# A change to a kernel

A Trainium2 kernel in raw Bass. Each change is traced through the code before it is run; then its result is given, and at the end why.

## The inputs

From the reference program:

~~~python
D_MODEL = 1024
BATCH = 1
SEQ = 256
DEPTH = 1
HEAD_DIM = 64
N_Q_HEADS = 8
N_KV_HEADS = 2
Q_PER_KV = N_Q_HEADS // N_KV_HEADS
ATTN_WIDTH = N_Q_HEADS * HEAD_DIM
KV_WIDTH = N_KV_HEADS * HEAD_DIM
WINDOW = 128
ATTN_BLOCK = WINDOW
ROPE_THETA = 10000.0
CONV_WIDTH = D_MODEL - ATTN_WIDTH
CONV_K = 3
IN_PROJ_WIDTH = ATTN_WIDTH + 2 * KV_WIDTH + 3 * CONV_WIDTH
SPLITS = (ATTN_WIDTH, ATTN_WIDTH + KV_WIDTH, ATTN_WIDTH + 2 * KV_WIDTH,
          ATTN_WIDTH + 2 * KV_WIDTH + CONV_WIDTH, ATTN_WIDTH + 2 * KV_WIDTH + 2 * CONV_WIDTH)
PEER_HEADS = 8
PEER_KEYS = 128
PEER_EXPERTS = PEER_KEYS * PEER_KEYS
PEER_TOPK = 16
PEER_QDIM = 256
PEER_HALF = PEER_QDIM // 2
PEER_CHUNK = 128
N_MOD = 6
EPS = 1e-6
NEG = -1e30
N_META = 16
S5_WIDTH = D_MODEL // 2
S5_GROUP = 16
S5_GROUPS = S5_WIDTH // S5_GROUP
S5_STATE = 64
DT_MIN = 1e-3
DT_MAX = 1e-1
M_HEADS = 4
M_DK = D_MODEL // 8
M_DV = D_MODEL // 4
M_QK_WIDTH = M_HEADS * M_DK
M_V_WIDTH = M_HEADS * M_DV
M_CHUNK = 64
def setup_inputs(seed=0):
    out = dict(first_inputs(seed))
    for name, value in second_inputs(seed + 1).items():
        if name != "x":
            out[name + "_2"] = value
    return out
def setup_inputs(seed=0):
    import zlib
    import numpy as np
    out = dict(_drawn_inputs(seed))
    spreads = {}
    factors = {'norm1_g': 6.857,
     'q_norm_g': 8.0,
     'k_norm_g': 8.0,
     'sinks': 64.0,
     'attn_out_g': 8.0,
     'conv_out_g': 8.0,
     'norm2_g': 8.0,
     'peer_wq': 3.906,
     'peer_subkeys': 3.933,
     'peer_u': 4.337,
     'peer_v': 3.873,
     'qk_conv_b_2': 8.0,
     's5_lambda_re_2': 64.0,
     's5_lambda_im_2': 58.248,
     's5_log_dt_2': 60.952,
     's5_b_re_2': 64.0,
     's5_b_im_2': 64.0,
     's5_c_re_2': 64.0,
     's5_c_im_2': 64.0,
     'm_norm_g_2': 7.803,
     'ln1_b_2': 2.681,
     'b_up_2': 4.607,
     'ln2_b_2': 2.759}
    for name, (base, spread) in spreads.items():
        noise = np.random.default_rng([zlib.crc32(name.encode()), seed]).standard_normal(out[name].shape)
        drawn = base * np.exp(spread * noise) if base else spread * noise
        out[name] = __import__('jax').numpy.asarray(drawn.astype(out[name].dtype))
    for name, factor in factors.items():
        out[name] = (out[name] * factor).astype(out[name].dtype)
    return out
~~~

## The kernel

This version passes the check below. Parts that the changes do not touch are left out, as marked.

~~~python
from contextlib import ExitStack
import math
import numpy as np
import concourse.bass as bass
from concourse import mybir
ALU = mybir.AluOpType
ACT = mybir.ActivationFunctionType
F32 = mybir.dt.float32
U32 = mybir.dt.uint32
I32 = mybir.dt.int32
X = mybir.AxisListType.X
P = 128
D = 1024
KD = D // P
SEQ = 256
TT = SEQ // P
META = 16
# ... lines 18 to 30 left out
HP = 2 * HEADS
S5G, S5H, S5P = 32, 16, 64
SI = S5G * S5P // P
MH, DK, DV = 4, 128, 256
# ... lines 35 to 45 left out
STEPS = 8
WINOGRAD = 7
PRODUCT_BANK = {1: 0, 2: 1, 3: 2, 5: 3, 7: 4, 6: 5, 4: 6}
LAST_BANK = 7
UP_PLACE = {1: (0, 0), 6: (0, 1), 2: (1, 0), 5: (1, 1), 3: (2, 0), 7: (2, 1), 4: (3, 0)}
UP_BANKS = 4
# ... lines 52 to 72 stand in the diff
PACK_AT, PACK_W = {}, 0
for _name, _w in PACK:
    PACK_AT[_name] = (PACK_W, PACK_W + _w)
    PACK_W += _w
U0, Q0, K0, V0, O0, IF0, GS0, GM0 = 0, 512, 1024, 1536, 2560, 3584, 3592, 4616
def plan():
    chunks, groups, lasts = [], [], []
    def add(name, w, c, n, k0=0, kt=KD, gs=(), last=None):
        chunks.append((name, w, k0, kt, c, n))
        groups.append(list(gs))
        lasts.append(last or (gs[-1] if gs else None))
    def ada(lo, hi, summed=True):
        for i in range(lo, hi):
# ... lines 86 to 101 left out
    ada(6, 8, summed=False)
# ... lines 103 to 112 left out
    by_tile = [(nm + str(t), m) for t in range(TT) for nm in ("u", "q2", "k2") for m in range(4)]
    for nm, c in (("u", U0), ("q2", Q0), ("k2", K0)):
# ... lines 115 to 141 left out
for _i, _nm in enumerate(("u1", "q21", "k21")):
    LAST_USE[LAST_ADA + 1 + _i] = (_nm, 3)
NARROW = {("wq", _i): (0, 1) for _i in range(8, HP)}
NARROW.update({("wqb", _i): (0, 1) for _i in range(8)})
NARROW.update({("ada", _i): (0, 1) for _i in (10, 11)})
NARROW.update({("wqa", _i): (2, 3) for _i in range(4)})
NARROW.update({("ada", 2): (0, 0), ("ada", 0): (1, 1), ("ada", 3): (6, 6), ("ada", 1): (7, 7)})
# ... lines 149 to 155 stand in the diff
    for _g in _gs:
        if _g in NARROW:
            _bank = NARROW[_g][_g[1] % 2]
        else:
            _bank = _next % ACC
# ... lines 161 to 183 stand in the diff
            return ctx.enter_context(nc.sbuf_tensor(name, shape, dt))
        def sem(name):
            return ctx.enter_context(nc.semaphore(name))
        def over(ap, axis, n):
            ap = ap.unsqueeze(axis)
            shape = list(ap.shape)
# ... lines 190 to 194 left out
        hbuf = sb("hbuf", [P, TT, D])
        modr = sb("modr", [P, 6 * D])
        wk = sb("work", [P, 8704])
        G = sb("gathered", [P, GW * D])
        vec = sb("vectors", [P, 4 * D])
        pack = sb("pack", [P, PACK_W])
        ident = sb("ident", [P, P])
# ... lines 202 to 226 left out
        psum = ctx.enter_context(nc.psum_tensor("psum", [P, 8, 512], F32))
# ... lines 228 to 233 left out
        S = G[:, 3848:4872].rearrange("p (j k) -> p j k", j=QPK)
# ... lines 235 to 242 left out
        def query_part(k, lo, hi):
            if k < 2:
                return spare_u[:, 512 * k + lo:512 * k + hi]
            if k < 4:
                return hbuf[:, 0, 512 * (k - 2) + lo:512 * (k - 2) + hi]
            if k < 6:
                return vec[:, 2816 + 512 * (k - 4) + lo:2816 + 512 * (k - 4) + hi]
            if k < 7:
                return vec[:, 2048 + lo:2048 + hi]
            if hi <= 256:
                return rope_t[:, :, :, :].rearrange("p a t n -> p (a t n)")[:, lo:hi]
            return mask[:, :, :].rearrange("p b n -> p (b n)")[:, lo - 256:hi - 256]
# ... lines 255 to 260 left out
        ada_part = vec[:, 2816:3840].rearrange("p (s n) -> p s n", s=2)
        rp = wk[:, 2304:3584].rearrange("p (n a b) -> p n a b", n=2, b=HD // 2)
        A1, A2, attn_g = vec[:, 0:D], vec[:, D:2 * D], vec[:, 2 * D:2 * D + AW]
        qg, kg = vec[:, 2560:2624], vec[:, 2624:2688]
        sinks = vec[:, 2688:2696]
        shift1, scale1, gate1, shift2, scale2, gate2 = (modr[:, D * i:D * (i + 1)] for i in range(6))
# ... lines 267 to 281 left out
        rows = G[:, :].rearrange("p (s n) -> p s n", s=NU + NV)
        u_rows = rows[:, 0:NU, :]
        def v_row(e):
            k = V_AT[e]
            if k < NV:
# ... lines 287 to 293 stand in the diff
        xmeta = wk[0:META, 4096:5120]
        bc_raw = wk[:, 5120:6144].rearrange("p (s i h) -> p s i h", s=4, i=SI)
        bb = wk[:, 6144:7168].rearrange("p (s i h) -> p s i h", s=4, i=SI)
        bd = wk[:, 7168:8192].rearrange("p (s n) -> p s n", s=2)
# ... lines 298 to 306 left out
        turn_a = modr[:, 4248:4792].rearrange("p (s i n) -> p s i n", s=2, i=SI)
        bdT = modr[:, 0:1024].rearrange("p (s q n) -> p s q n", s=2, q=4)
        cd = modr[:, 1024:2048].rearrange("p (s i n) -> p s i n", s=2, i=SI)
        qk_in = modr[:, 2048:4248].rearrange("p (m n) -> p m n", m=8)
        gyT = uT[:, :, META:LEN]
        row_a = modr[0:MH, 4792:5608].rearrange("p (s n) -> p s n", s=3)
        meta_part = modr[:, 5632:6144]
# ... lines 314 to 320 left out
        num_banks = [psum[:, b:b + 2, 0:DV + 1] for b in (6, 4)]
        QW = 4 * LEN
        s5t = [wk[:, QW * i:QW * (i + 1)].rearrange("p (i n) -> p i n", i=4) for i in range(8)]
        PT = wk[:, 0:3072].rearrange("p (b h n) -> p b h n", b=3, h=MH)
# ... lines 325 to 327 left out
        m_norm, ln1_g, ln1_b = vec[:, 0:D], vec[:, D:2 * D], vec[:, 2 * D:3 * D]
        ln2_g, ln2_b = modr[:, 0:D], modr[:, D:2 * D]
# ... lines 330 to 333 left out
        up_first, up_common = (G[:, 11264 + 256 * _i:11520 + 256 * _i].rearrange("p (m n) -> p m n", m=2)
# ... lines 335 to 346 left out
        v_full = [sem(f"v_full{i}") for i in range(NV + 4 * RING)]
        S_ = {}
        def flag(name):
            if name not in S_:
                S_[name] = sem(name)
            return S_[name]
        def group_wait(eng, name, i):
            g = (name, i)
            eng.wait_ge(bank_full[GROUP_BANK[g]], GROUP_USE[g] + 1)
# ... lines 356 to 400 left out
        def read_wait(eng, name, i):
            g = (name, i)
            eng.wait_ge(bank_free[GROUP_BANK[g]], GROUP_USE[g] + 1)
        def summed_wait(eng, t):
            eng.wait_ge(flag("expert_summed"), EXPERTS * (t + 1))
        def tile_range(t):
            return (0 if t == 0 else META + P), META + (t + 1) * P
# ... lines 408 to 412 left out
        def _(sp):
            for c, (_, w, k0, kt, col, n) in enumerate(CHUNKS):
                b = BEFORE[c]
                if c == FRONT:
                    turn_wait(sp, "h1", 1, 1)
                    src = T[w].rearrange("(k p) n -> p k n", p=P)[:, :, col:col + n]
                    for lo, hi, part in ((0, 4, modr[:, 0:2 * D]), (4, 6, hbuf[:, 1, :]), (6, 8, vec[:, 0:D])):
                        sp.dma_start(part.rearrange("p (k n) -> p k n", n=n), src[:, lo:hi, :]).then_inc(
                            out_full, 16)
                    continue
                if c == LATE_QUERY:
                    sp.wait_ge(flag("conv_merged"), 2)
                    sp.wait_ge(flag("attn_normed"), 2)
                    group_wait(sp, "ada", 7)
                    src = T[w].rearrange("(k p) n -> p k n", p=P)[:, :, col:col + n]
                    for part, rows_ in ((spare_u[:, 0:D], src[:, 0:2, :]), (vec[:, 2816:3840], src[:, 4:6, :])):
                        sp.dma_start(part.rearrange("p (k n) -> p k n", n=n), rows_).then_inc(query_full, 16)
                    sp.dma_start(vec[:, 2048:2560], src[:, 6, :]).then_inc(query_full, 16)
# ... lines 431 to 434 left out
                    sp.dma_start(hbuf[:, 0, :].rearrange("p (k n) -> p k n", n=n), src[:, 2:4, :]).then_inc(
                        query_full, 16)
                    continue
                if b in LAST_USE:
# ... lines 439 to 441 left out
                    else:
                        group_wait(sp, name, i)
# ... lines 444 to 447 left out
                if c == LAST_ADA + 1:
                    turn_read_wait(sp, "sc", TT - 1, 3)
                    group_wait(sp, "ada", 11)
# ... lines 451 to 455 left out
                if c in (LAST_ADA + 1, LAST_ADA + 2):
                    sp.wait_ge(flag("expert_summed"), SPILL_DONE[SLOT[c]])
                if c == LAST_ADA + 3:
                    sp.wait_ge(flag("expert_summed"), TT * EXPERTS - LATE_LOAD)
# ... lines 460 to 462 left out
                if c == LAST_ADA + 4:
                    sp.wait_ge(flag("h0_ready"), TT)
                    for i, lo in ((0, V0), (1, O0), (2, GS0), (3, GM0)):
                        sp.dma_start(vec[:, D * i:D * (i + 1)], rowvec("b_in_2", lo, lo + D)).then_inc(
# ... lines 467 to 472 left out
        def _(pool):
# ... lines 474 to 506 left out
            def gather_u(e):
                r, k, slot = e // ROUTE, e % ROUTE, e % NU
# ... lines 509 to 515 left out
                ).then_inc(u_full[slot], 16)
            def gather_v(e):
                r, k, slot = e // ROUTE, e % ROUTE, V_AT[e]
                if V_BEFORE[e] is not None:
                    pool.wait_ge(flag("expert_summed"), V_BEFORE[e] + 1)
                elif slot >= NV:
# ... lines 522 to 524 left out
                    else:
                        group_wait(pool, *last)
# ... lines 527 to 533 left out
                ).then_inc(v_full[slot], 16)
            gather_u(0)
            for e in range(TT * EXPERTS):
                if e + 1 < TT * EXPERTS:
                    gather_u(e + 1)
                gather_v(e)
            for t in range(3):
                for n in range(2):
                    read_wait(pool, "v2", 3 * n + t)
            pool.wait_ge(flag("in_bias2"), 64)
            v_bias = vec[:, 0:D].rearrange("p (h n) -> p h n", h=MH)
# ... lines 545 to 547 left out
            for i, (nm, dst) in enumerate((("o2", otok), ("gs", gs), ("gm", gm))):
                for j in range(2 * TT):
                    read_wait(pool, nm, j)
                pool.tensor_tensor(dst, dst, over(vec[:, D * (i + 1):D * (i + 2)], 1, TT),
# ... lines 552 to 560 left out
        def _(pe):
            used = [0]
            w_out = [None, None]
            def begin_turn(*u):
# ... lines 565 to 574 stand in the diff
                        last = pe.transpose(bank[:, j * rows_:(j + 1) * rows_],
                                            src[:, k * P:(k + 1) * P], ident[0:rows_, 0:rows_])
                    last.then_inc(turned, 1)
            def next_chunk():
                c = used[0]
                used[0] += 1
                if c == FRONT:
                    pe.wait_ge(out_full, 48)
                    return lambda k, lo, hi: out_parts[k][:, lo:hi]
                if c == LATE_QUERY:
                    pe.wait_ge(query_full, 96)
                    return lambda k, lo, hi: query_part(k, lo, hi)
# ... lines 587 to 589 left out
                return lambda k, lo, hi: w[:, k, lo:hi]
            def group(name, i, lhs, rhs, kt, m, n, mid=None):
# ... lines 592 to 594 left out
                for k in range(kt):
                    last = pe.matmul(psum[0:m, bank, 0:n], lhs(k), rhs(k),
# ... lines 597 to 603 left out
            def by_feature(name, i, w, m, lo, hi):
                group(name, i, lambda k: w(k, m * P, (m + 1) * P), lambda k: featT[:, k, lo:hi],
                      KD, P, hi - lo)
            def ada(i, w=None):
                bank = begin_turn("ada", i, 0)
                row = i < 4
                if row:
                    pe.matmul(bank[0:32, :], ones[0:1, 0:32], modr[0:1, 512 * i:512 * (i + 1)],
                              start=True, stop=False)
                w = next_chunk() if w is None else w
# ... lines 614 to 626 left out
            def tile_by_tile(name, src, ready, products, turn=None, before=None):
# ... lines 628 to 634 left out
                for t in range(TT):
                    if t == 0:
                        tile(0)
                        if before:
                            pe.wait_ge(flag(before), 1)
# ... lines 640 to 648 left out
            def first_chunk(name, ready, nm):
# ... lines 650 to 652 left out
                for t in range(TT):
                    lo, hi = t * P, (t + 1) * P
# ... lines 655 to 716 left out
            def turn_rotated(t):
# ... lines 718 to 724 left out
                pe.transpose(bank[:, 0:P], qkr[:, t, AW:QKW], ident[:, :]).then_inc(turned, 1)
# ... lines 726 to 811 left out
            def second_out(ks):
# ... lines 813 to 818 left out
                if ks[-1] == 3:
# ... lines 820 to 836 left out
            transpose_tile("h2", 0, hbuf[:, 0, :], ready=(flag("h2_ready"), 1))
            turn_read_wait(pe, "h2", 0, 1)
            wq_w = {0: next_chunk()}
            for a in range(4):
                by_feature("wqa", a, wq_w[0], a, 0, P)
            pe.wait_ge(flag("in_sk"), 16)
            for a in range(4):
                read_wait(pe, "wqa", a)
# ... lines 845 to 850 left out
            for a in range(4, 8):
                by_feature("wqa", a, wq_w[1], a % 4, 0, P)
# ... lines 853 to 855 left out
            for a in range(4, 8):
                read_wait(pe, "wqa", a)
            score_step(1, 0)
            def sum_expert(e):
# ... lines 860 to 866 stand in the diff
            in2_chunks = {}
            def tile_columns(nm, t):
                if t == 0:
                    in2_chunks[nm] = next_chunk()
                lo, hi = tile_range(t)
                for m in range(4):
                    by_feature(nm + str(t), m, in2_chunks[nm], m, lo, hi)
            for e in range(EXPERTS):
                sum_expert(e)
                if e == TURN_H2:
                    transpose_tile("h2", 1, hbuf[:, 1, :], ready=(flag("h2_ready"), 2))
                if e == min(WQB_AT):
                    turn_read_wait(pe, "h2", 1, 1)
                if e in WQB_AT:
                    a = WQB_AT[e]
                    by_feature("wqb", a, wq_w[a // 4], a % 4, P, SEQ)
                if e in WQ_AT:
                    a = WQ_AT[e]
                    by_feature("wq", a, wq_w[a // 4], a % 4, 0, SEQ)
                for b, t in SCORE_AT.get(e, ()):
                    for a in range(4 * b, 4 * b + 4):
                        read_wait(pe, "wqb" if b < 2 else "wq", a)
                    score_step(b, t)
                if e in ADA_AT:
                    ada(ADA_AT[e])
# ... lines 892 to 894 left out
                if e - 4 in ADA_AT:
                    ada_sum(ADA_AT[e - 4])
                if e in LN0_AT:
                    i = LN0_AT[e]
                    bank = begin_turn("ln0", i, 0)
                    if i == 0:
# ... lines 901 to 923 stand in the diff
                for q in range(4):
                    last = pe.transpose(bank[:, q * P:(q + 1) * P], bd[:, c, q * P:(q + 1) * P],
                                        ident[:, :])
                last.then_inc(turned, 1)
            tile_columns("k2", 0)
            transpose_tile("h0", 1, hbuf[:, 1, :], ready=(flag("h0_ready"), 2))
            turn_read_wait(pe, "h0", 1, 1)
            def s5_in(q, i):
                if i == 0:
                    read_wait(pe, "u1", q)
# ... lines 934 to 940 left out
                for j in range(2):
                    lo = 32 * (2 * (i // 2) + j)
                    pe.matmul(psum[:, 6 + j, 0:LEN], bdT[lo:lo + 32, c, q, :], uT[lo:lo + 32, q, :],
                              start=True, stop=True).then_inc(flag("bu_full"), 1)
            def s5_out(q):
# ... lines 946 to 948 left out
                for i in range(4):
                    for c in range(2):
                        last = pe.matmul(psum[32 * i:32 * i + 32, 6, 0:SEQ], cd[:, c, 4 * q + i, :],
                                         s5t[2 + c][:, i, META:LEN], start=(c == 0), stop=(c == 1))
                last.then_inc(flag("y_full"), 1)
            lo1, hi1 = tile_range(1)
            for m in range(4):
                by_feature("u1", m, in2_chunks["u"], m, lo1, hi1)
            for m in range(4):
                s5_in(0, m)
                by_feature("q21", m, in2_chunks["q2"], m, lo1, hi1)
            for m in range(4):
                by_feature("k21", m, in2_chunks["k2"], m, lo1, hi1)
# ... lines 962 to 1041 left out
            for b in range(3):
                nr = META if b == 0 else P
                lo = 0 if b == 0 else META + (b - 1) * P
                for hh in range(2):
# ... lines 1046 to 1049 left out
                    first = P if b == 2 else 0
# ... lines 1051 to 1085 left out
            def up_products(n, w):
# ... lines 1087 to 1101 left out
                if n == 2:
                    for m in range(4):
                        read_wait(pe, "up", m)
                elif n > 2:
                    pe.wait_ge(flag("up_mixed"), 2 * (n - 2))
                for i, (bank, side) in UP_PLACE.items():
# ... lines 1108 to 1112 left out
                    for m in range(2):
                        at = 256 * side + P * m
# ... lines 1115 to 1157 left out
            for i, bank in enumerate((LAST_BANK, PRODUCT_BANK[1], PRODUCT_BANK[6], PRODUCT_BANK[2])):
                t, half = i // 2, i % 2
# ... lines 1160 to 1163 left out
                for k in range(4):
                    last = pe.matmul(psum[:, bank, :], ffT[:, 28 + k, t * P:(t + 1) * P],
                                     w(k, 512 * half, 512 * (half + 1)), start=(k == 0), stop=(k == 3))
                last.then_inc(flag("down_done"), 1)
        @block.scalar
        def _(act):
# ... lines 1170 to 1172 left out
            load(modr[0:1, 0:2 * D], T["ada_b"][0:2 * D].partition_broadcast(1), "in_mod")
# ... lines 1174 to 1192 left out
            def read_ada(i):
                at = ADA_ORDER.index(i)
                if at >= 2:
                    group_wait(act, "ada", ADA_ORDER[at - 2])
                read_turn(ada_part[:, ADA_ORDER.index(i) % 2, :], turn_bank("ada", i, 0), "ada", i, 0)
            act.wait_ge(flag("in_x"), 16)
            act.wait_ge(flag("consts"), 1)
            for t in range(TT):
                row_root(xres[:, t, :], t, junk_a, D, "n1_sd")
# ... lines 1202 to 1209 stand in the diff
                group_wait(act, name, i)
                src = bank_of(name, i)[0:m, 0:n]
                ins = act.activation(dst, src, func, **kw) if func else act.copy(dst, src)
                read_out(ins, name, i)
# ... lines 1214 to 1222 left out
            def head_roots(t):
                act.wait_ge(flag("qk_ss"), t + 1)
                at = slice(10 * t, 10 * t + 10)
                root(qrs[:, at], qss[:, at], HD, eps_c, "qk_sd")
# ... lines 1227 to 1234 left out
            load(modr[:, 2 * D:], rowvec("ada_b", 2 * D, 6 * D), "in_mod2")
# ... lines 1236 to 1281 left out
            def keep_rows(t):
                act.wait_ge(flag("h2_ready"), t + 1)
                act.copy(h2_rows[t], hbuf[:, t, :]).then_inc(flag("h2_kept"), 1)
# ... lines 1285 to 1297 left out
            to_features("h2", 0, 0)
# ... lines 1299 to 1315 left out
            def weigh_expert(e):
                r, k, col = e // ROUTE, e % ROUTE, e % TOPK
                act.wait_ge(flag("dot_ready"), e + 1)
                act.activation(gel[:, col:col + 1], dots[:, col:col + 1], ACT.Gelu_apprx_tanh)
                act.drain()
                if e in (0, TOPK) or (k == 0 and r):
                    act.wait_ge(flag("gate_ready"), route_step(e) + 1)
# ... lines 1323 to 1331 stand in the diff
                at = t if at is None else at
                act.activation(sd[0:rows_, t:t + 1], mv[0:rows_, at, 1:2], ACT.Sqrt,
                               bias=ln_eps_c[0:rows_, :]).then_inc(flag(name + "_sd"), 1)
            def read_columns(nm, t, m):
                lo, hi = tile_range(t)
                if nm == "u":
                    dst = uT[:, m, lo:hi]
                else:
                    dst = qk_in[:, (0 if nm == "q2" else 4) + m, 3 + lo:3 + hi]
                at = 4 * ("u", "q2", "k2").index(nm) + m
                group_wait(act, nm + str(t), m)
                read_out(act.activation(dst, bank_of(nm + str(t), m)[:, 0:hi - lo], ACT.Identity,
                                        bias=pk("b_uqk")[:, at:at + 1]), nm + str(t), m)
            for e in range(EXPERTS):
                weigh_expert(e)
                if e == TURN_H2 + 4:
                    to_features("h2", 1, P)
                if e - 1 in WQB_AT:
                    read_queries("wqb", WQB_AT[e - 1], 1)
                if e - 1 in WQ_AT:
                    a = WQ_AT[e - 1]
                    group_wait(act, "wq", a)
                    src = bank_of("wq", a)[:, 0:SEQ].rearrange("p (t n) -> p t n", t=TT)
                    read_out(act.copy(qpT[:, :, a, :], src), "wq", a)
                for b, t in SCORE_AT.get(e - 1, ()):
# ... lines 1357 to 1364 stand in the diff
                if e == 6:
                    softmax_exp(1)
                if e == 18:
                    softmax_exp(2)
                if e % ROUTE == 12 and e > ROUTE:
# ... lines 1370 to 1393 stand in the diff
                    act.activation(sinv, thk, ACT.Sin).then_inc(flag("s5_tab"), 1)
                if e == 117:
                    turn_tables()
            for c in range(2):
# ... lines 1398 to 1400 left out
            for m in range(4):
                read_columns("k2", 0, m)
            to_features("h0", 1, META + P)
            def s5_read(q, i):
                if q and i == 0:
                    act.wait_ge(flag("bu_taken"), q)
                for j in range(2):
                    act.wait_ge(flag("bu_full"), 8 * q + 2 * i + j + 1)
                    act.copy(s5t[6 + i % 2][:, 2 * (i // 2) + j, :],
                             psum[:, 6 + j, 0:LEN]).then_inc(flag("bu_read"), 1)
            for m in range(4):
                read_columns("u", 1, m)
            for m in range(4):
                s5_read(0, m)
                read_columns("q2", 1, m)
            for m in range(4):
                read_columns("k2", 1, m)
# ... lines 1418 to 1425 left out
            def read_value(i):
                n, t = i // 3, i % 3
                m = META if t == 0 else P
                group_wait(act, "v2", i)
                src = bank_of("v2", i)[0:m, :].rearrange("p (h n) -> p h n", h=2)
                read_out(act.copy(vals_of[0:m, t, 2 * n:2 * n + 2, :], src), "v2", i)
            def read_meta_parts(n):
                if n:
                    group_wait(act, "v2", 3 * (n - 1))
# ... lines 1435 to 1515 left out
            def square(n):
                sl = ffT[:, 4 * n:4 * n + 4, :]
                act.drain()
                act.activation(sl, sl, ACT.Square).then_inc(flag("ff_ready"), 1)
# ... lines 1520 to 1522 left out
            for n in range(1, 8):
                act.wait_ge(flag("up_full"), UP_BANKS * (n - 1) + 1)
                act.copy(up_first, psum[:, UP_BANKS * (n % 2), 0:256].rearrange("p (m n) -> p m n", m=2)).then_inc(
# ... lines 1526 to 1532 left out
            act.copy(first_kept, psum[:, PRODUCT_BANK[1], :]).then_inc(flag("first_kept"), 1)
# ... lines 1534 to 1536 left out
        def _(dve):
            def tt(o, a, b, op):
                return dve.tensor_tensor(o, a, b, op)
# ... lines 1540 to 1578 left out
            def add_mod(i):
                group_wait(dve, "ada", i)
                if i == 4:
                    dve.wait_ge(flag("in_mod2"), 16)
                sl = modr[:, 512 * i:512 * (i + 1)]
                read_out(tt(sl, sl, bank_of("ada", i), ALU.add), "ada", i)
# ... lines 1585 to 1589 left out
            for half in range(2):
                sl = slice(512 * half, 512 * (half + 1))
                group_wait(dve, "ada", 2 + half)
# ... lines 1593 to 1597 left out
                group_wait(dve, "ada", half)
                dve.drain()
                tt(hbuf[:, 0, sl], hbuf[:, 0, sl], bank_of("ada", half), ALU.add).then_inc(
# ... lines 1601 to 1603 left out
            def modulated(t, gain, shift, name):
                stt(hbuf[:, t, :], xres[:, t, :], rs[:, t:t + 1], gain, ALU.mult, ALU.mult)
                dve.drain()
                tt(hbuf[:, t, :], hbuf[:, t, :], shift, ALU.add).then_inc(flag(name), 1)
            dve.wait_ge(flag("in_vec"), 16 * 3)
            dve.wait_ge(flag("rope_tab"), 1)
            for t in range(TT):
                read_wait(dve, "q1", t)
                read_wait(dve, "kv1", t)
                at = slice(10 * t, 10 * t + 10)
# ... lines 1614 to 1643 left out
            def gate_convolution(m):
                read_wait(dve, "cc", m)
                group_wait(dve, "cu", m)
                sl = hp[:, m, 2:2 + SEQ]
# ... lines 1648 to 1656 left out
            def finish_convolution():
                dve.drain()
                for m in range(CT):
                    group_wait(dve, "cb", m)
# ... lines 1661 to 1738 left out
            def residual(t, n):
                i = TT * n + t
                group_wait(dve, "out1", i)
# ... lines 1742 to 1745 left out
                sl = xres[:, t, 512 * n:512 * (n + 1)]
# ... lines 1747 to 1752 left out
            group_wait(dve, "ada", 9)
            turn_read_wait(dve, "P", 1, 3)
            turn_wait(dve, "ada", 7, 0)
            dve.tensor_copy(ada_part[:, 1, :], turn_bank("ada", 7, 0)).then_inc(turn_read, 1)
# ... lines 1757 to 1760 left out
            tt(hbuf[:, 0, :], hbuf[:, 0, :], shift2, ALU.add).then_inc(flag("h2_ready"), 1)
            attention_norm(1)
            def route_piece(n, i):
                r = 0 if n < 2 else n - 1
                h0, h1 = (n, n + 1) if n < 2 else (0, 2)
# ... lines 1766 to 1784 left out
                elif i == 5:
# ... lines 1786 to 1788 left out
                    dve.tensor_copy(ids_f.rearrange("p h s k -> p (h s) k")[:, 2 * h0:2 * h1, :],
                                    ids_u[:, 2 * h0:2 * h1, :])
# ... lines 1791 to 1802 left out
                elif i == 10:
                    for h in heads:
                        dve.max_index(pos_u[:, h, 8:16], top[:, h, 8:16], cand[:, h, :])
                    dve.tensor_copy(rsm[:, h0:h1].unsqueeze(2), top[:, hs, 0:1])
                elif i == 11:
                    tt(top[:, hs, :], top[:, hs, :], over(rsm[:, h0:h1], 2, TOPK),
# ... lines 1809 to 1814 left out
                elif i in (13, 16):
                    oh = onehot.rearrange("p (n a) -> p n a", a=TOPK)[:, cols, :]
                    tt(oh, over(ab_f[:, (i - 13) // 3, cols], 2, TOPK),
                       over(iota16[:, :], 1, TOPK * (h1 - h0)), ALU.is_equal)
                elif i in (14, 17):
                    oh4 = onehot.rearrange("p (h j a) -> p h j a", h=2, a=TOPK)[:, hs]
                    tt(oh4, oh4, over(ids_f[:, hs, (i - 14) // 3, :], 2, TOPK), ALU.mult)
                elif i in (15, 18):
                    oh = onehot.rearrange("p (n a) -> p n a", a=TOPK)[:, cols, :]
                    dve.tensor_reduce(pick[:, (i - 15) // 3, cols], oh, X, ALU.add)
# ... lines 1825 to 1838 stand in the diff
                    dve.wait_ge(flag("h2_kept"), t + 1)
                dve.wait_ge(u_full[slot], 16 * (e // NU + 1))
                if e >= TOPK:
                    dve.wait_ge(flag("diag_full"), e - TOPK + 1)
                dve.tensor_tensor_reduce(u_rows[:, slot, :], u_rows[:, slot, :], h2_rows[t], 1.0,
# ... lines 1844 to 1858 stand in the diff
            residual(1, 0)
            def variance(src, t, name, rows_=P, at=None):
                at = t if at is None else at
                if src is not None:
                    for half in range(2):
                        dve.bn_stats(bn[0:rows_, t, half, :], src[:, 512 * half:512 * (half + 1)])
                dve.drain()
                dve.bn_aggr(mv[0:rows_, at, :], bn[0:rows_, t, :, :]).then_inc(flag(name + "_var"), 1)
            def normalise(dst, src, t, g, b, name, ready=None, rows_=P, at=None):
                at = t if at is None else at
                dve.drain()
                stt(dst, src, mv[0:rows_, at, 0:1], g, ALU.subtract, ALU.mult)
                inverse_root(name, t, rows_)
                last = stt(dst, dst, rs[0:rows_, t:t + 1], b)
                if ready:
                    last.then_inc(flag(ready), 1)
            def read_sum(t):
# ... lines 1876 to 1882 stand in the diff
                tt(xres[:, t, :], xres[:, t, :], peer_out, ALU.add)
                dve.drain()
                variance(xres[:, t, :], t, "l0")
                normalise(hbuf[:, t, :], xres[:, t, :], t, ln0_g, ln0_b, "l0", "h0_ready")
            def first_tile_input(i):
                if i == 0:
                    tt(xres[:, 0, :], xres[:, 0, :], peer_out, ALU.add)
                elif i == 1:
                    turn_read_wait(dve, "ln0", 3, 0)
                    for half in range(2):
                        dve.bn_stats(bn[0:META, 1, half, :], xmeta[:, 512 * half:512 * (half + 1)])
                elif i == 2:
                    for half in range(2):
                        dve.bn_stats(bn[:, 0, half, :], xres[:, 0, 512 * half:512 * (half + 1)])
                    dve.bn_aggr(mv[0:META, TT, :], bn[0:META, 1, :, :]).then_inc(flag("me_var"), 1)
                elif i == 3:
                    dve.bn_aggr(mv[:, 0, :], bn[:, 0, :, :]).then_inc(flag("l0_var"), 1)
                elif i == 4:
                    stt(xmeta, xmeta, mv[0:META, TT, 0:1], ln0_g[0:META, :], ALU.subtract, ALU.mult)
                elif i == 5:
                    stt(hbuf[:, 0, :], xres[:, 0, :], mv[:, 0, 0:1], ln0_g, ALU.subtract, ALU.mult)
                elif i == 6:
                    dve.wait_ge(flag("me_sd"), 1)
                    dve.reciprocal(rs[0:META, 1:2], sd[0:META, 1:2])
                    dve.wait_ge(flag("l0_sd"), 1)
                    dve.reciprocal(rs[:, 0:1], sd[:, 0:1])
                elif i == 7:
                    stt(xmeta, xmeta, rs[0:META, 1:2], ln0_b[0:META, :]).then_inc(flag("meta_ready"), 1)
                elif i == 8:
                    stt(hbuf[:, 0, :], hbuf[:, 0, :], rs[:, 0:1], ln0_b).then_inc(flag("h0_ready"), 1)
# ... lines 1913 to 1915 left out
            def s5_argument_piece(i):
                if i == 0:
                    dve.wait_ge(flag("s5_dt_exp"), 1)
                    tt(lr, lre, s5_dt[:, :], ALU.mult)
                    tt(th, lim, s5_dt[:, :], ALU.mult)
                    tt(n2, lre, lre, ALU.mult)
                    tt(tb, lim, lim, ALU.mult)
                elif i == 1:
                    tt(n2, n2, tb, ALU.add)
                    turns_of(s5k, th, 0)
                    dve.drain()
                    dve.tensor_copy(ta, s5k)
                    dve.drain()
                    stt(thk, ta, -C1, th)
                elif i == 2:
                    dve.reciprocal(n2, n2)
                    reduced_rest(thk, ta)
                elif i == 3:
                    turns_of(s5k, th, 1)
                    dve.drain()
                    dve.tensor_copy(ta, s5k)
                    dve.drain()
                    stt(thc, ta, -C1, th)
                elif i == 4:
                    reduced_rest(thc, ta, 1).then_inc(flag("s5_args"), 1)
# ... lines 1941 to 2015 left out
            def table_piece(q, i):
                a, b = (s5t[2], s5t[3]) if q == 0 else (s5t[4], s5t[5])
                r = slice(4 * q, 4 * q + 4)
                def prod(o, ca, cb):
                    tt(o.rearrange("p i (a b) -> p i a b", b=16), over(turn_a[:, ca, r, :], 3, 16),
                       over(turn_b[cb][:, r, :], 2, 17), ALU.mult)
                if i == 0:
                    if q == 0:
                        dve.wait_ge(flag("turn_tab"), 1)
                    prod(a, 0, 0)
                elif i == 1:
                    prod(b, 1, 1)
                elif i == 2:
                    tt(s5t[0], a, b, ALU.subtract)
                elif i == 3:
                    prod(a, 1, 0)
                elif i == 4:
                    prod(b, 0, 1)
                elif i == 5:
                    tt(s5t[1], a, b, ALU.add)
            for e in range(EXPERTS):
                dot_expert(e)
                if e == 0:
                    residual(1, 1).then_inc(flag("x1_ready"), 1)
                if e == 5:
                    inverse_root("n2", 1)
# ... lines 2042 to 2065 stand in the diff
            dve.memset(qk_in[:, :, 0:3], 0.0)
            dve.memset(cd, 0.0)
            dve.drain()
            cre, cim = (bc_raw[:, s, :, :] for s in (2, 3))
# ... lines 2070 to 2075 left out
            def tables(q):
                for i in range(6):
                    table_piece(q, i)
# ... lines 2079 to 2108 left out
            def s5_y(q):
                dve.wait_ge(flag("y_full"), q + 1)
                stt(gyT[:, q, :], gyT[:, q, :], pk("s5_d")[:, q:q + 1],
                    psum[:, 6, 0:SEQ]).then_inc(flag("y_read"), 1)
# ... lines 2113 to 2138 left out
            for m in range(4):
                read_wait(dve, "q21", m)
                read_wait(dve, "k21", m)
# ... lines 2142 to 2160 left out
            parts = [PT[0:META, 0, :, :], PT[:, 1, :, :], PT[:, 2, :, P:SEQ]]
# ... lines 2162 to 2165 left out
            for b in (1, 2):
                sl = PT[:, b, :, (b - 1) * P:b * P]
# ... lines 2168 to 2184 left out
            for t in range(TT):
                for hh in range(2):
                    at = slice(MH * t + 2 * hh, MH * t + 2 * hh + 2)
# ... lines 2188 to 2224 left out
            for t in range(TT):
                for n in range(2):
                    i = TT * n + t
                    sl = slice(512 * n, 512 * (n + 1))
                    group_wait(dve, "mo", i)
# ... lines 2230 to 2233 left out
            def residual(src, t, half):
                sl = slice(512 * half, 512 * (half + 1))
# ... lines 2236 to 2239 left out
            for t in range(TT):
                for n in range(2):
                    i = TT * n + t
                    group_wait(dve, "wo", i)
# ... lines 2244 to 2333 left out
            def product(i):
                dve.wait_ge(flag("product_full"), LAST_PRODUCTS.index(i) + 1)
# ... lines 2336 to 2359 left out
            for t in range(TT):
                for half in range(2):
                    sl = slice(512 * half, 512 * (half + 1))
# ... lines 2363 to 2422 left out
~~~

## The check

Each version is built for the chip and then run in the instruction-level simulator with its race detector on. The run must end, and the outputs must be finite and agree with the reference within bounds. A version can fail by a data race, a semaphore race, a deadlock, NaN or inf, wrong values, a read of memory that it has not written, or a refusal by the build. The simulator fills memory that was never written with NaN and refuses most reads of bytes that still belong to an earlier tile. The race detector takes semaphore waits and drains, with what follows from them, as order. Queue order serves between TensorE's matmuls and transposes, except in the row-tile case below; on another engine it does not order a compute instruction's write after an earlier compute instruction's read, whatever the distance. It also counts as data races, when nothing orders them, two engines on one PSUM bank and 32-partition quadrant, reads included; two matmuls from different row tiles of one tiling mode into one bank and quadrant; and two Pool instructions in which different Q7 cores both read or both write the same 16 partitions, the cores being counted from each operand's start partition. A wait on an engine's compute instruction covers its earlier compute instructions. Most reads of SBUF or PSUM bytes last written under another tensor's name are refused, padding included.

## Change 1, to the kernel above

~~~diff
--- before.py
+++ after.py
@@ -52,21 +52,26 @@
 LAST_PRODUCTS = (1, 6, 2, 5, 3, 7, 4)
 NU = 5
 NV = 7
-SPILL = {2: (62, 246), 1: (62, 146), 0: (62, 146)}
+SPILL = {2: (62, 246), 1: (62, 168), 0: (62, 168)}
 ACC = 4
 ROUTE = 2 * TOPK
 EXPERTS = HEADS * TOPK
 H2_BANK = (6, 0)
-SUM_BANK = 2
 TURN_H2 = 6
 SPILL_LAST = {2: ("turn", ("ada", 11, 0)), 1: ("group", ("wqb", 7)), 0: ("group", ("wq", 11))}
+ND, MORE_DIAG = 8, 76
 WQB_AT = {11: 0, 13: 1, 15: 2, 16: 3, 30: 4, 32: 5, 34: 6, 36: 7}
 WQ_AT = {18: 8, 21: 9, 24: 10, 27: 11, 40: 12, 43: 13, 46: 14, 49: 15}
 SCORE_AT = {28: [(2, 0), (2, 1)], 38: [(0, 1), (1, 1)], 51: [(3, 0), (3, 1)]}
 ADA_AT = {58: 11}
 GATE_SUM_AT = 54
 LATE_LOAD = 5
-LN0_AT = {96: 0, 98: 1, 100: 2, 102: 3}
+READ_LAG = 6
+META_AT = 43
+H0_AT = (50, 51)
+U0_AT = {58: 0, 62: 1, 66: 2, 70: 3}
+Q20_AT = {76: 0, 80: 1, 84: 2, 88: 3}
+LN0_AT = {84: 0, 88: 1, 92: 2, 96: 3}
 ADA_ORDER = (2, 0, 3, 1, 4, 5, 8, 9, 6, 7, 10, 11)
 PACK = [("c", KD), ("conv_w", 3 * CT), ("conv_g", CT), ("b_uqk", 12), ("qk_w", 32), ("qk_b", 8),
         ("lam_re", SI), ("lam_im", SI), ("s5_d", 4), ("b_up", FF // P)]
@@ -149,7 +154,7 @@
 for _i in range(TT):
     NARROW.update({("q1", _i): (2, 3), ("kv1", _i): (0, 1)})
 for _i in range(4):
-    NARROW.update({("u0", _i): (6, 7), ("q20", _i): (6, 7), ("k20", _i): (0, 1)})
+    NARROW.update({("u0", _i): (2, 3), ("q20", _i): (2, 3), ("k20", _i): (0, 1)})
 GROUP_BANK, GROUP_USE = {}, {}
 _next, _uses = 0, [0] * 8
 for _gs in GROUPS:
@@ -161,23 +166,23 @@
             _next += 1
         GROUP_BANK[_g], GROUP_USE[_g] = _bank, _uses[_bank]
         _uses[_bank] += 1
-def place_v():
+def rotate(first, more):
     at, before, turn = [], [], []
     last, uses = {}, {}
     for e in range(TT * EXPERTS):
-        open_ = list(range(NV))
-        for r in sorted(SPILL):
-            lo, hi = SPILL[r]
-            if lo <= e < hi:
-                open_ += [NV + 4 * r + j for j in range(4)]
-        slot = min(open_, key=lambda k: (last.get(k, -1), k))
-        at.append(slot)
-        before.append(last.get(slot))
-        turn.append(uses.get(slot, 0))
-        last[slot], uses[slot] = e, uses.get(slot, 0) + 1
+        places = first + [k for lo, hi, ks in more if lo <= e < hi for k in ks]
+        k = min(places, key=lambda k: (last.get(k, -1), k))
+        at.append(k)
+        before.append(last.get(k))
+        turn.append(uses.get(k, 0))
+        last[k], uses[k] = e, uses.get(k, 0) + 1
     return at, before, turn
-V_AT, V_BEFORE, V_TURN = place_v()
+V_AT, V_BEFORE, V_TURN = rotate(list(range(NV)), [(lo, hi, range(NV + 4 * r, NV + 4 * r + 4))
+                                                  for r, (lo, hi) in sorted(SPILL.items())])
 SPILL_DONE = {r: 1 + max(e for e in range(TT * EXPERTS) if (V_AT[e] - NV) // 4 == r) for r in SPILL}
+D_AT, D_BEFORE, _ = rotate(list(range(ND)), [(MORE_DIAG, TT * EXPERTS, range(ND, 2 * ND))])
+def sum_bank(e):
+    return 2 if e < EXPERTS else 6
 def build(nc, T, out):
     with ExitStack() as ctx:
         def sb(name, shape, dt=F32):
@@ -287,7 +292,8 @@
                 return rows[:, NU + k, :]
             return ring[:, (k - NV) // 4, D * ((k - NV) % 4):D * ((k - NV) % 4 + 1)]
         h2_rows = [psum[:, b:b + 2, :].rearrange("p b n -> p (b n)") for b in H2_BANK]
-        diag = modr[:, 0:D].rearrange("p (s n) -> p s n", s=8)
+        diag = [modr[:, P * i:P * (i + 1)] for i in range(ND)]
+        diag += [vec[:, 2 * D + P * i:2 * D + P * (i + 1)] for i in range(ND)]
         peer_out = modr[:, D:2 * D]
         gate_part = peer_out[:, 0:512]
         ln0_g, ln0_b = vec[:, 0:D], vec[:, D:2 * D]
@@ -565,10 +571,10 @@
                 if turn_no[u] >= 2:
                     pe.wait_ge(turn_read, turn_no[u] - 1)
                 return turn_bank(*u)
-            def transpose_tile(name, t, src, rows_=P, ready=None):
-                for q in range(2):
+            def transpose_tile(name, t, src, rows_=P, ready=None, parts=(0, 1)):
+                for q in parts:
                     bank = begin_turn(name, t, q)
-                    if ready and q == 0:
+                    if ready and q == parts[0]:
                         pe.wait_ge(*ready)
                     for j in range(4):
                         k = 4 * q + j
@@ -860,7 +866,7 @@
                 pe.wait_ge(v_full[V_AT[e]], 16 * (V_TURN[e] + 1))
                 pe.wait_ge(flag("diag_full"), e + 1)
                 for half in range(2):
-                    mm = pe.matmul(psum[:, SUM_BANK + half, :], diag[:, e % 8, :],
+                    mm = pe.matmul(psum[:, sum_bank(e) + half, :], diag[D_AT[e]],
                                    v_row(e)[:, 512 * half:512 * (half + 1)],
                                    start=(e % EXPERTS == 0), stop=(e % EXPERTS == EXPERTS - 1))
                 mm.then_inc(flag("expert_summed"), 1)
@@ -901,23 +907,23 @@
                         pe.wait_ge(flag("in_ln0"), 48)
                     pe.matmul(bank, ones[0:1, :], vec[0:1, 512 * i:512 * (i + 1)],
                               start=True, stop=True).then_inc(turned, 1)
-            pe.wait_ge(flag("sum_read"), 1)
             for e in range(EXPERTS):
                 sum_expert(EXPERTS + e)
-                if e == 40:
+                if e == META_AT:
                     transpose_tile("meta", 0, xmeta, rows_=META, ready=(flag("meta_ready"), 1))
-                    transpose_tile("h0", 0, hbuf[:, 0, :], ready=(flag("h0_ready"), 1))
+                if e in H0_AT:
+                    transpose_tile("h0", 0, hbuf[:, 0, :], ready=(flag("h0_ready"), 1),
+                                   parts=(H0_AT.index(e),))
+                if e == min(U0_AT):
+                    pe.wait_ge(flag("sum_read"), 1)
                     turn_read_wait(pe, "h0", 0, 1)
-                if e == 44:
                     in2_chunks["u"] = next_chunk()
-                if e in (44, 46, 48, 50):
-                    m = (e - 44) // 2
-                    by_feature("u0", m, in2_chunks["u"], m, *tile_range(0))
-                if e == 60:
+                if e in U0_AT:
+                    by_feature("u0", U0_AT[e], in2_chunks["u"], U0_AT[e], *tile_range(0))
+                if e == min(Q20_AT):
                     in2_chunks["q2"] = next_chunk()
-                if e in (60, 62, 64, 66):
-                    m = (e - 60) // 2
-                    by_feature("q20", m, in2_chunks["q2"], m, *tile_range(0))
+                if e in Q20_AT:
+                    by_feature("q20", Q20_AT[e], in2_chunks["q2"], Q20_AT[e], *tile_range(0))
             pe.wait_ge(flag("bd_ready"), 1)
             for c in range(2):
                 bank = begin_turn("bd", c, 0)
@@ -1202,8 +1208,8 @@
             act.wait_ge(flag("rope_reduced"), 1)
             act.activation(rope_t[:, 0:2, :, :], rope_t[:, 0:2, :, :], ACT.Sin).then_inc(
                 flag("rope_tab"), 1)
-            def to_features(name, t, lo, width=P):
-                for q in range(2):
+            def to_features(name, t, lo, width=P, parts=(0, 1)):
+                for q in parts:
                     src = turn_bank(name, t, q)[:, 0:4 * width].rearrange("p (j n) -> p j n", j=4)
                     read_turn(featT[:, 4 * q:4 * q + 4, lo:lo + width], src, name, t, q)
             def read_group(dst, name, i, n=512, m=P, func=None, **kw):
@@ -1323,9 +1329,11 @@
                 act.activation(wgt[:, col:col + 1], gel[:, col:col + 1], ACT.Copy,
                                scale=expert_gate[:, r % 2, k:k + 1])
                 act.drain()
-                if e >= 8:
-                    act.wait_ge(flag("expert_summed"), e - 7)
-                act.activation(diag[:, e % 8, :], ident[:, :], ACT.Copy,
+                if D_BEFORE[e] is not None:
+                    act.wait_ge(flag("expert_summed"), D_BEFORE[e] + 1)
+                elif D_AT[e] >= ND:
+                    group_wait(act, "ada", 11)
+                act.activation(diag[D_AT[e]], ident[:, :], ACT.Copy,
                                scale=wgt[:, col:col + 1]).then_inc(flag("diag_full"), 1)
             def ln_root(t, name, rows_=P, at=None):
                 act.wait_ge(flag(name + "_var"), t + 1)
@@ -1357,8 +1365,8 @@
                     read_scores(b, t)
                 if e - 3 in ADA_AT:
                     read_ada(ADA_AT[e - 3])
-                if e - 1 in LN0_AT:
-                    i = LN0_AT[e - 1]
+                if e - READ_LAG in LN0_AT:
+                    i = LN0_AT[e - READ_LAG]
                     read_turn(vec[:, 512 * i:512 * (i + 1)], turn_bank("ln0", i, 0), "ln0", i, 0)
                 if e == 70:
                     keep_rows(1)
@@ -1370,24 +1378,25 @@
                     softmax_exp(e // ROUTE + 2)
             for e in range(EXPERTS):
                 weigh_expert(EXPERTS + e)
-                if e == 26:
+                if e == 29:
                     act.wait_ge(flag("me_var"), 1)
                     act.activation(sd[0:META, 1:2], mv[0:META, TT, 1:2], ACT.Sqrt,
                                    bias=ln_eps_c[0:META, :]).then_inc(flag("me_sd"), 1)
                     ln_root(0, "l0")
-                if e == 41:
+                if e == META_AT + READ_LAG:
                     to_features("meta", 0, 0, META)
-                    to_features("h0", 0, META)
-                if e in (45, 47, 49, 51):
-                    read_columns("u", 0, (e - 45) // 2)
-                if e in (61, 63, 65, 67):
-                    read_columns("q2", 0, (e - 61) // 2)
+                if e - READ_LAG in H0_AT:
+                    to_features("h0", 0, META, parts=(H0_AT.index(e - READ_LAG),))
+                if e - READ_LAG in U0_AT:
+                    read_columns("u", 0, U0_AT[e - READ_LAG])
+                if e - READ_LAG in Q20_AT:
+                    read_columns("q2", 0, Q20_AT[e - READ_LAG])
                 if e % ROUTE == 12 and e < 3 * ROUTE:
                     softmax_exp(4 + e // ROUTE + 2)
-                if e == 76:
+                if e == 68:
                     act.wait_ge(flag("in_dt"), 16)
                     act.activation(s5_dt[:, :], s5_dt[:, :], ACT.Exp).then_inc(flag("s5_dt_exp"), 1)
-                if e == 94:
+                if e == 88:
                     act.wait_ge(flag("s5_args"), 1)
                     act.activation(mag, lr, ACT.Exp)
                     act.activation(cosv, thc, ACT.Sin)
@@ -1825,14 +1834,17 @@
                 elif i == 19:
                     stt(expert_idx[:, r % 2, cols], pick[:, 0, cols], float(KEYS),
                         pick[:, 1, cols]).then_inc(flag("idx_ready"), 1)
+                elif i == 20:
                     dve.wait_ge(flag("top_exp"), n + 1)
                     dve.tensor_reduce(rsm[:, 2 + h0:2 + h1], top[:, hs, :], X, ALU.add)
-                elif i == 20:
+                elif i == 21:
                     dve.reciprocal(rsm[:, 2 + h0:2 + h1], rsm[:, 2 + h0:2 + h1])
-                elif i == 21:
+                elif i == 22:
                     tt(expert_gate[:, r % 2, cols].rearrange("p (h k) -> p h k", k=TOPK), top[:, hs, :],
                        over(rsm[:, 2 + h0:2 + h1], 2, TOPK), ALU.mult).then_inc(flag("gate_ready"), 1)
-            ROUTE_PIECES, FIRST_NEXT = 22, 6
+            ROUTE_PIECES, FIRST_NEXT = 23, 6
+            PIECE_AT = {k: k for k in range(20)}
+            PIECE_AT.update({27: 20, 28: 21, 29: 22})
             def dot_expert(e):
                 slot, col, t = e % NU, e % TOPK, e // EXPERTS
                 if e % EXPERTS == 0:
@@ -1844,15 +1856,15 @@
                                          0.0, ALU.mult, ALU.add, dots[:, col:col + 1])
                 dve.drain().then_inc(flag("dot_ready"), 1)
                 r, k = e // ROUTE, e % ROUTE
-                if e < ROUTE_PIECES // 2:
-                    route_piece(1, 2 * e)
-                    dve.drain()
-                    route_piece(1, 2 * e + 1)
+                if e < (ROUTE_PIECES + 1) // 2:
+                    for i in range(2 * e, min(2 * e + 2, ROUTE_PIECES)):
+                        dve.drain()
+                        route_piece(1, i)
                 if 0 <= e - FIRST_NEXT < ROUTE_PIECES:
                     dve.drain()
                     route_piece(2, e - FIRST_NEXT)
-                if r and r + 1 < STEPS and k < ROUTE_PIECES:
-                    route_piece(r + 2, k)
+                if r and r + 1 < STEPS and k in PIECE_AT:
+                    route_piece(r + 2, PIECE_AT[k])
             for i in range(ROUTE_PIECES):
                 route_piece(0, i)
                 dve.drain()
@@ -1876,7 +1888,8 @@
                 summed_wait(dve, t)
                 for half in range(2):
                     sl = slice(512 * half, 512 * (half + 1))
-                    last = tt(peer_out[:, sl], psum[:, SUM_BANK + half, :], gate2[:, sl], ALU.mult)
+                    last = tt(peer_out[:, sl], psum[:, sum_bank(EXPERTS * t) + half, :], gate2[:, sl],
+                              ALU.mult)
                 last.then_inc(flag("sum_read"), 1)
             def second_input(t):
                 dve.drain()
@@ -2042,24 +2055,26 @@
                     modulated(1, A2, shift2, "h2_ready")
                 if e == GATE_SUM_AT + 6:
                     add_mod(10)
-                if e - 10 in ADA_AT:
-                    add_mod(ADA_AT[e - 10])
+                if e - 24 in ADA_AT:
+                    add_mod(ADA_AT[e - 24])
             for e in range(EXPERTS):
                 dot_expert(EXPERTS + e)
-                if e == 1:
+                if e == 14:
                     read_sum(0)
-                if ROUTE_PIECES <= e < ROUTE_PIECES + 9:
-                    first_tile_input(e - ROUTE_PIECES)
-                if 88 <= e < 93:
-                    s5_argument_piece(e - 88)
+                if 21 <= e < 27:
+                    first_tile_input(e - 21)
+                if 40 <= e < 43:
+                    first_tile_input(e - 34)
+                if 80 <= e < 85:
+                    s5_argument_piece(e - 80)
                 if 96 <= e < 100:
                     s5_factor_piece(e - 96)
                 if 100 <= e < 116:
                     s5_angle_piece(e - 100)
                 if 116 <= e < 120:
                     s5_matrix_piece(e - 116)
-                if 120 <= e < 126:
-                    table_piece(0, e - 120)
+                if 122 <= e < 128:
+                    table_piece(0, e - 122)
             read_sum(1)
             second_input(1)
             dve.memset(vtok[:, :, :, DV:DV + 1], 1.0)
~~~

### Trace

1. The hunks, in order.
- Constants: `SPILL` ends move from 146 to 168. `SUM_BANK` goes. `ND`, `MORE_DIAG`, `READ_LAG`, `META_AT`, `H0_AT`, `U0_AT` and `Q20_AT` come in, and `LN0_AT` moves to 84..96.
- `NARROW`: u0 and q20 go from banks 6,7 to 2,3.
- `place_v` becomes `rotate`, which also gives `D_AT`/`D_BEFORE`. `sum_bank(e)` returns 2 or 6.
- `diag` becomes 16 tiles: modr 0:1024 and vec 2048:3072.
- `transpose_tile`/`to_features` gain `parts`.
- `sum_expert`: new banks and diag index.
- PE second loop: the `sum_read` wait moves to e=58, with new trip numbers.
- ACT: diag waits, a read lag of 6, and square-root and S5 trips moved.
- DVE route pieces: 23 of them, with the `top_exp` wait in piece 20, at k=27.
- DVE `dot_expert`: pieces by `PIECE_AT`.
- `read_sum` uses `sum_bank`.
- DVE loops: `add_mod(11)` moves from e=68 to e=82, `read_sum(0)` moves from e=1 to e=14, and input and S5 pieces move.

2. `SPILL`. Does a later weight load overwrite a value row still in use? `SPILL_DONE` is recomputed from `V_AT`, and the loader waits `expert_summed >= SPILL_DONE[SLOT[c]]`. The last spilled index for slots 0 and 1 is at most 167. The PE takes the u chunk at 128+58=186, after sum 186, so the load never waits on a sum behind the chunk. No cycle.

3. Sums for tile 1 go to banks 6,7. `H2_BANK = (6, 0)` puts h2_rows[0] in banks 6,7, which DVE reads in dots 0..127. Can matmul 128 collide with dot 127? PE waits `diag_full >= 129`. ACT gives that after `dot_ready >= 129`, which is raised on a drain after dot 128. Dot 127 is finished by then, and dot 128 reads banks 0,1. Ordered. `read_sum(1)` reads 6,7. The first printed later matmul there is `s5_in`, after a transpose that waits `h0_ready >= 2`, which DVE raises after `read_sum(1)`. Closed by that wait.

4. u0 and q20 in banks 2,3. The tile-0 sum lies there until `read_sum(0)` at DVE e=14. PE waits `sum_read >= 1` at e=58, ahead of the first u0 group. `GROUP_USE` is recomputed and the issue order is still u0, q20, k20. Closed.

5. Diag tiles. For e<76 the rotation takes slot e%8. e=8 has `D_BEFORE` 0, so it waits for sum count 1, the same as `e - 7`. From 76 the unused slots 8..15 sort first (last = -1). e=76..83 take them and wait `group_wait(act, "ada", 11)`, a group that PE issued at e=62 after consuming ada_part. vec 2816:3072 overlaps ada_part and query_part 4. The last wq product is at e=49 and the ada 11 sum closes the ada_part use, so the PE wait covers both. Later reuse waits `D_BEFORE[e] + 1`. Closed.

6. Route pieces. Does a gate arrive in time? Step 1: pieces 0..22 run at e=0..11, and piece 20 at e=10 waits `top_exp` 2, which ACT gives at e=6. Step 2: piece 20 at e=26, with ACT's exponent at e=18. Middle: at r=2, k=27 (e=91), with ACT at e=76. Piece 22 at k=29 precedes trip 96. The expert_gate slot it fills is (r+1)%2, last read in step r-1. The dot at e waits `diag_full >= e-15`, past that step. Closed.

7. First-tile pieces. i=0..5 run at e=21..26. ACT takes `me_var` at e=29 (raised at e=23). i=6 at e=40 waits for the square roots. i=7 at 41 gives `meta_ready`, and PE transposes at 43. i=8 at 42 gives `h0_ready`, used at 50 and 51, and ACT reads 6 trips later. No wait points forward.

8. `add_mod(11)` at the later trip. Which bank does it read? `NARROW.update({("ada", _i): (0, 1) for _i in (10, 11)})` and `NARROW[_g][_g[1] % 2]` give index 1, so bank 1. `add_mod` does `tt(sl, sl, bank_of("ada", i), ALU.add)` with sl = modr 5632:6144, the second half of gate2. PE fills the group by `ada_sum` at e=62 (e-4 = 58).

9. Who else touches bank 1 in these trips? ACT runs `if e == 70: keep_rows(1)`, unchanged. That does `act.wait_ge(flag("h2_ready"), t + 1)` and then `act.copy(h2_rows[t], hbuf[:, t, :])`. h2_rows[1] is psum banks 0 and 1, all 512 columns each. The body has no wait on a read of ada 11.

10. Order before the change: DVE did `add_mod(11)` in trip 68. ACT's trip 70 first waits `dot_ready >= 71`, raised by DVE's drain after dot 70, thus after the add. The read preceded the copy.

11. Order after it: the add is in DVE trip 82, after dot 82. ACT's trip 70 still waits only for dot 70. Does anything force the add before the copy? Only `dot_ready >= 83` would cover even the dot ahead of it, and ACT meets that in its own trip 82, after the copy in program order.

12. Does anything force the copy before the add? Dot 82 waits `diag_full >= 82 - 16 + 1 = 67`, raised in ACT trip 66, before the copy. Route piece 18 in trip 82 (k=18) has no printed exponent wait, and the next `top_exp` wait is at trip 91. `group_wait(dve, "ada", 11)` concerns PE at e=62. `h2_kept >= 2` is awaited only at dot 128. So ACT's write and DVE's read of bank 1 are unordered both ways. In the likely timing ACT, following the dots closely, overwrites gate sums with h2 rows before DVE reads them, so gate2's upper half would be wrong too.

13. The new ACT line at e>=76, `group_wait(act, "ada", 11)`, waits for the PE's fill rather than DVE's read, and comes after trip 70. It does not close step 12. The Trainium skill's PSUM page also says that two different engines on one bank and quadrant must be kept apart by a semaphore.

14. Weighing: the other moved reads and waits close. The remaining fault is the ACT copy of h2 row 1 into banks 0,1 against the DVE read of ada 11 in bank 1, present on every schedule since no semaphore links them. Wrong values would follow from the same fault, but the unordered pair is met first. The forecast is a data race.

Verdict before the run: it fails with a data race (chance of passing: 4 in 100).

### Result

The version failed with a data race.

~~~text
PsumBankConflict: PSUM bank conflict (core 0): Activation WRITE(psum) and the earlier PE WRITE(psum) both use PSUM bank 1, partitions 0-31, and nothing orders them: the earlier instruction is PE instruction #754 and engine Activation is only synchronized with PE instructions through #753.
Prior Instruction I-3419 :  PE Matmult wait:S[bank_free1]>=17 out=[dt.float32@psum_set+512:[[4096, 128], [1, 512]]] in=[dt.float32@vectors_set+3328:[[4096, 128], [1, 512]], dt.float32@quarter_rows_set:[[128, 128], [1, 128]]] start_tensor_calc=True stop_tensor_calc=True tile_size=(128, 128) tile_position=(0, 0)  update:S[bank_full1]++1
Current Instruction I-6363 : ACT TensorCopy wait:S[h2_ready]>=2 out=[dt.float32@psum_set:[[4096, 128], [1, 1024]]] in=[dt.float32@hbuf_set+1024:[[2048, 128], [1, 1024]]]  update:S[h2_kept]++1
~~~

## Trying a fix

I-3419 (PE #754) fills bank 1 for ada 11; I-6363 is `keep_rows(1)`, synchronized only through #753. DVE's later read lost its place between. Moving the copy past trip 82 supplies both orders and keeps the moved add.

~~~diff
--- before.py
+++ after.py
@@ -1369,5 +1369,5 @@
                     i = LN0_AT[e - READ_LAG]
                     read_turn(vec[:, 512 * i:512 * (i + 1)], turn_bank("ln0", i, 0), "ln0", i, 0)
-                if e == 70:
+                if e == 84:
                     keep_rows(1)
                 if e == 6:
~~~

Trip 84 on ACT first waits `dot_ready >= 85`, raised by a DVE drain after `add_mod(11)`, whose `group_wait` covers the PE fill. Both orders then reach the copy. `h2_kept >= 2` is needed only by dot 128, and all counts stay the same. Remaining risks are a left-out line that reuses `hbuf[:, 1, :]` between the two trips, and a second fault among the moved pieces that this stop hid. Chance of passing: 82 in 100.

The patched version passed the check.

The run confirms that moving `keep_rows(1)` cures the reported pair; the patched version was not run on a chip. Steps 8 to 12 did not name that pair: steps 12 and 14 name "ACT's write and DVE's read". The patch keeps the later add and gives up 14 trips of slack before dot 128. The order hangs on trip numbers 82 and 84. "Needed only by dot 128" rests on printed lines.

## Why change 1 failed

The bank rule decides: two engines may not use one PSUM bank and quadrant unordered. It is the checker's, and the Trainium skill's PSUM page has it too. PE's sum for ada 11 comes in trip 62 (`e - 4`). Before the change `add_mod(11)` ran in DVE trip 68, after waiting for that sum, and ACT's trip-70 wait for `dot_ready` 71 carried both the sum and the read to the copy. `e - 24` removed that chain.

On a chip. Harm is possible: h2 rows or the gate sum can be overwritten, or a collision raised.

The trace in hindsight. The forecast was right. Steps 8 to 11 decided it and hold. The analysis is incomplete: steps 12 and 14 pair the copy only with DVE's read, while the message reports the PE write of the same group, left unordered by the same move. Step 13 saw that the new `group_wait` comes after trip 70 without drawing that pair. The result confirms the lost order before the copy. It does not name the DVE pair or show wrong values. Step 3 rested on printed users of banks 6 and 7, with other lines left out; the patched version, which keeps those banks, answers that for the checker.

To carry over. When a PSUM read is moved later, list every later read or write of that bank on other engines. Check whether the moved read was what ordered them after both the read and the producing matmul.
